# A change to a kernel

A Trainium2 kernel in Tile for eight cores. Each change is traced through the code before it is run; then its result is given, and at the end why.

## The inputs

From the reference program:

~~~python
D_MODEL = 1024
BATCH = 1
SEQ = 128
DEPTH = 2
DEC_BATCH = 1
DEC_SEQ = 512
PAST_LEN = 128
GRID_W = 64
N_MIXERS = 2
N_MLA = (DEPTH + 1) // 2
N_FOURIER = DEPTH // 2
N_HEADS = 8
QK_NOPE = 128
QK_ROPE = 64
V_DIM = 128
Q_LORA = 512
KV_LORA = 256
AXIS_FREQS = QK_ROPE // 4
ROPE_THETA = 10000.0
N_FGROUPS = 4
FGROUP_DIM = D_MODEL // N_FGROUPS
D_FF = 2816
N_MOD = 9
Q_BLOCK = 128
EPS = 1e-6
ATTN_SCALE = 1.0 / math.sqrt(QK_NOPE + QK_ROPE)
kernel_name = "mla_fnet_macaron_dit_step"
_drawn_inputs = setup_float32
def setup_float32(seed: int = 0) -> dict:
    key = jax.random.key(0)
    ks = jax.random.split(key, 24)
    f32 = jnp.float32
    D = D_MODEL
    nrm = lambda k, shape, s: (jax.random.normal(k, shape, f32) * s)
    return {
        "x_prompt": nrm(ks[0], (BATCH, SEQ, D), 1.0),
        "x_sample": nrm(ks[1], (DEC_BATCH, DEC_SEQ, D), 1.0),
        "cache_ckv": nrm(ks[2], (DEC_BATCH, N_MLA, PAST_LEN, KV_LORA), 1.0),
        "cache_kpe": nrm(ks[3], (DEC_BATCH, N_MLA, PAST_LEN, QK_ROPE), 1.0),
        "c": nrm(ks[4], (DEC_BATCH, D), 1.0),
        "c_ctx": nrm(ks[5], (D,), 1.0),
        "w_mod": nrm(ks[6], (DEPTH, D, N_MOD * D), 0.5 * D ** -0.5),
        "b_mod": nrm(ks[7], (DEPTH, N_MOD * D), 0.01),
        "norm_g": 1.0 + nrm(ks[8], (DEPTH, 3, D), 0.05),
        "ffn_wg": nrm(ks[9], (DEPTH, 2, D, D_FF), D ** -0.5),
        "ffn_wu": nrm(ks[10], (DEPTH, 2, D, D_FF), D ** -0.5),
        "ffn_wd": nrm(ks[11], (DEPTH, 2, D_FF, D), D_FF ** -0.5),
        "mla_w_dq": nrm(ks[12], (N_MLA, D, Q_LORA), D ** -0.5),
        "mla_q_norm": 1.0 + nrm(ks[13], (N_MLA, Q_LORA), 0.05),
        "mla_w_uq": nrm(ks[14], (N_MLA, Q_LORA, N_HEADS * (QK_NOPE + QK_ROPE)), Q_LORA ** -0.5),
        "mla_w_dkv": nrm(ks[15], (N_MLA, D, KV_LORA + QK_ROPE), D ** -0.5),
        "mla_kv_norm": 1.0 + nrm(ks[16], (N_MLA, KV_LORA), 0.05),
        "mla_w_ukv": nrm(ks[17], (N_MLA, KV_LORA, N_HEADS * (QK_NOPE + V_DIM)), KV_LORA ** -0.5),
        "mla_w_o": nrm(ks[18], (N_MLA, N_HEADS * V_DIM, D), (N_HEADS * V_DIM) ** -0.5),
        "fourier_w": nrm(ks[19], (N_FOURIER, D, D), D ** -0.5),
        "fourier_b": nrm(ks[20], (N_FOURIER, D), 0.01),
        "final_norm": 1.0 + nrm(ks[21], (D,), 0.05),
    }
def setup_float32(seed=0):
    import zlib
    import numpy as np
    out = dict(_drawn_inputs(seed))
    spreads = {}
    factors = {'cache_ckv': 6.644, 'cache_kpe': 8.0, 'b_mod': 3.95, 'mla_q_norm': 8.0, 'fourier_b': 8.0}
    for name, (base, spread) in spreads.items():
        noise = np.random.default_rng([zlib.crc32(name.encode()), seed]).standard_normal(out[name].shape)
        drawn = base * np.exp(spread * noise) if base else spread * noise
        out[name] = __import__('jax').numpy.asarray(drawn.astype(out[name].dtype))
    for name, factor in factors.items():
        out[name] = (out[name] * factor).astype(out[name].dtype)
    return out
def setup_inputs():
    return {k: jnp.asarray(v).astype(jnp.bfloat16) for k, v in setup_float32(0).items()}
~~~

## The kernel

This version passes the check below. Parts that the changes do not touch are left out, as marked.

~~~python
import math
import numpy as np
import ml_dtypes
from concourse import mybir, bass
BF = mybir.dt.bfloat16
F32 = mybir.dt.float32
HF = mybir.dt.float16
I32 = mybir.dt.int32
AF = mybir.ActivationFunctionType
OP = mybir.AluOpType
AX = mybir.AxisListType
ALL8 = ("core_a", "core_b", "hbm")
GROUPS = [list(range(8))]
D = 1024
EPS = 1e-6
RS_A, RS_B, RS_C = 0.3755185729625816, -3.334411152138097, 4.997395799114189
SCALE = 1.0 / math.sqrt(192.0)
SPLIT = [(16, 48), (48, 80)]
FF_M = [(0, 128), (128, 128), (256, 96)]
def input_shard_spec():
    return {
        "x_prompt": (None, ALL8, None),
        "x_sample": (None, ALL8, None),
        "ffn_wg": (None, None, None, ALL8),
        "ffn_wu": (None, None, None, ALL8),
        "ffn_wd": (None, None, ALL8, None),
        "mla_w_uq": (None, None, ALL8),
        "mla_w_ukv": (None, None, ALL8),
        "fourier_w": (None, None, ALL8),
        "fourier_b": (None, ALL8),
    }
# ... lines 32 to 74 left out
    def __init__(self):
        self.t = None
    def fire(self, t):
        self.t = t
class Order:
    def __init__(self, banks):
        self.free = {"PE": 0.0, "DVE": 0.0, "ACT": 0.0, "DMA": 0.0}
        self.lat = {"PE": 0.15, "DVE": 0.13, "ACT": 0.12, "DMA": 0.0}
        self.banks = banks
        self.tasks = []
        self.n = 0
        self.now = 0.0
    def spawn(self, gen, prio=5):
        self.n += 1
        task = [gen, prio, self.n, self.now, None, None, 0.0]
        self.tasks.append(task)
        self.step(task, None)
    def step(self, task, value):
        try:
            task[4] = task[0].send(value)
            while isinstance(task[4], tuple) and task[4][0] == "prio":
                task[1] = task[4][1]
                task[4] = task[0].send(None)
        except StopIteration:
            self.tasks.remove(task)
    def start_of(self, task):
        req, ready = task[4], task[3]
        if not (isinstance(req, tuple) and req[0] == task[5] and req[0] != "DVE"):
            ready += task[6]
        if isinstance(req, Ev):
            return None if req.t is None else max(ready, req.t)
        if isinstance(req, (int, float)):
            return ready + req
        if req[0] == "bank":
            return ready if self.banks[req[1]] else None
        return max(ready, self.free[req[0]])
    def tasks_left(self):
        return len(self.tasks) > 1
    def give(self, kind, bank):
        self.banks[kind].append(bank)
    def run(self):
        while self.tasks:
            best = None
            for task in self.tasks:
                s = self.start_of(task)
                if s is None:
                    continue
                pr = task[4][2] if isinstance(task[4], tuple) and len(task[4]) > 2 else task[1]
                key = (s + 0.04 * min(pr, 9), task[2], s)
                if best is None or key < best[0]:
                    best = (key, task)
# ... lines 126 to 138 left out
    def __init__(self, name, c0, c1, cond):
        self.name, self.c0, self.c1, self.cond = name, c0, c1, cond
        self.t = c1 - c0
        self.T = 8 * self.t
        self.e0, self.e1 = 8 * c0, 8 * c1
def _pe(cols, n=1):
    return ("PE", max(cols / 1950.0, 0.027 * n))
def _dve(n, fast=False):
    return ("DVE", 0.06 + n / (1920.0 if fast else 960.0))
def _act(n, ap=False):
    return ("ACT", 0.08 + n * 0.00072 + (0.09 if ap else 0.0))
def kernel(tc, ins, outs):
# ... lines 151 to 157 left out
    ET = mybir.EngineType
    with tc.sbuf_pool(name="const", bufs=1) as cp, \
# ... lines 160 to 163 left out
        od = Order({"s": [f"s{i}" for i in range(7)]})
        uid = [0]
        def tile_of(bank, name, dt=F32):
            n = 512
            uid[0] += 1
            return pp.tile([128, n if dt == F32 else 2 * n], dt, name=f"{name}_{uid[0]}_{int(od.now * 10)}", tag=bank, bufs=1)
        pace = [None]
        def mm(*a, **k):
            pace[0] = nc.tensor.matmul(*a, **k)
            return pace[0]
        recent = []
        def load(dst, src, paced=False):
            i = nc.sync.dma_start(out=dst, in_=src)
            n = depth()
            if paced and len(recent) >= n:
                tc.add_manual_dep(i.ins, recent[-n], sync_dep, reason="few loads in flight")
            recent.append(i.ins.name)
            if paced and pace[0] is not None:
                tc.add_manual_dep(i.ins, pace[0].ins.name, sync_dep, reason="stagger")
            return i
# ... lines 184 to 186 left out
            def send(cc, slots):
                return cc.remote_dma_broadcast_einops(dst, src, remote_sem=slots[0], local_sem=slots[1], **pattern)
# ... lines 189 to 196 left out
            def arrive():
                cc.wait_inc(slots[0], n, acquire=[dst])
                cc.wait_inc(slots[1], sent_inc, acquire_for_writing=[src])
            arrivals.append(arrive)
            return cc, slots[2:]
        def allgather(dst, src, stream, **k):
            return exchange(dst, src, stream, repeat="R p f -> S p R f", **k)
        def allgather_k(dst, src, stream, **k):
            return exchange(dst, src, stream, repeat="R p k t -> S p k R t", **k)
        def alltoall(dst, src, stream, **k):
            return exchange(dst, src, stream, rearrange="R p S f -> S p R f", **k)
        def alltoall_m(dst, src, stream, **k):
            return exchange(dst, src, stream, rearrange="R p m S t -> S p R m t", **k)
        pid = nc.sync.partition_id()
        PR = St("P", 0, 16, 0)
        S1 = St("A", SPLIT[0][0], SPLIT[0][1], 1)
        S2 = St("B", SPLIT[1][0], SPLIT[1][1], 1)
        ALL = [PR, S1, S2]
        consts = cp.tile([128, 256], BF, name="consts")
        ident = consts[:, 0:128]
        dupm = consts[:, 128:256]
        identh = cp.tile([128, 128], HF, name="identh")
        vt = cp.tile([128, 128], BF, name="vt")
        wmA = cp.tile([128, 8, 384], BF, name="wmA", tag="wmA")
        xin = cp.tile([80, 1024], BF, name="xin", tag="xin")
        bm = [cp.tile([72, 128], BF, name=f"bm{l}") for l in range(2)]
        ones = cp.tile([128, 128], BF, name="ones")
        i1024, i512, i256 = [cp.tile([128, 128], BF, name=f"i{n}") for n in (1024, 512, 256)]
        epsr = cp.tile([128, 32], BF, name="epsr")
        condT = cp.tile([128, 2, 8], HF, name="condT")
        modv = cp.tile([128, 2, 72, 2], F32, name="modv")
        bmT = cp.tile([128, 2, 72], F32, name="bmT")
        vecs = cp.tile([128, 64], F32, name="vecs")
        for st in ALL:
            st.nxt = st.via = None
            st.y = cp.tile([128, 8, st.t], F32, name=f"y{st.name}")
        gsv = cp.tile([128, 2, 3, 8, 2], F32, name="gsv")
        gav = cp.tile([128, 2, 3, 8, 2], F32, name="gav")
        gtn = cp.tile([128, 3, 8], F32, name="gtn")
        normg = vecs[:, 0:48].rearrange("p (l i k) -> p l i k", l=2, i=3)
        fing = vecs[:, 48:56]
        scr = cp.tile([128, 8], F32, name="scr")
        w_mod = ins["w_mod"]
        ev = {}
        def E(*k):
            return ev.setdefault(k, Ev())
        def fire(*k):
            E(*k).fire(od.now)
        flight = [Ev() for _ in range(8)]
        hot = [0]
        def heat(on=True):
            hot[0] += on
        def depth():
            return 8 if od.now < 16.0 else 2 if hot[0] else 5
        for e in flight:
            e.fire(0.0)
        def landed(*k):
            def later(e=flight[-1]):
                yield e
                yield 0.5
                fire(*k)
            od.spawn(later(), 9)
        def slot(us):
            yield flight[-depth()]
            e = Ev()
            flight.append(e)
            def move():
                yield 1.2
                yield ("DMA", us)
                yield 0.5
                e.fire(od.now)
            od.spawn(move(), 9)
        def xfer(us, hot_=False):
            arrive = arrivals.pop()
            yield 0.6
            yield ("DMA", us)
            yield 0.7
            arrive()
            hot[0] -= hot_
        W = {}
        def load_ffn(l, f, paced):
            wg = wp.tile([128, 8, 352], BF, name=f"wg{l}{f}", tag="wg")
            wu = wp.tile([128, 8, 352], BF, name=f"wu{l}{f}", tag="wu")
            wd = wp.tile([128, 3, 1024], BF, name=f"wd{l}{f}", tag="wd")
# ... lines 281 to 300 left out
        def loader():
# ... lines 302 to 308 left out
                     w_mod[0, 512 * h:512 * h + 512, bass.ds(pid * 384, 384)].rearrange("(k p) f -> p k f", p=128))
            load(bm[0][:], ins["b_mod"][0, :].rearrange("(b p) -> b p", p=128))
            load(vt[16:64, :], ins["norm_g"][:, :, :].rearrange("l i (k p) -> (l i k) p", p=128))
            load(vt[64:72, :], ins["final_norm"][:].rearrange("(k p) -> k p", p=128))
            load(vt[72:76, :], ins["mla_q_norm"][0, :].rearrange("(k p) -> k p", p=128))
            load(vt[76:78, :], ins["mla_kv_norm"][0, :].rearrange("(k p) -> k p", p=128))
            load(bm[1][:], ins["b_mod"][1, :].rearrange("(b p) -> b p", p=128))
            od.free["DMA"] = 6.2
            E("l0").fire(3.8)
            yield from load_ffn(0, 0, False)
            wm = cp.tile([128, 8, 768], BF, name="wmC", tag="wm")
            W["C"] = wm
            for h in range(8):
                yield from slot(0.6)
                load(wm[:, h, :], w_mod[0, h * 128:(h + 1) * 128, bass.ds(pid * 768 + 3072, 768)], True)
            landed("w", "C")
            wdq = cp.tile([128, 8, 896], BF, name="wdq", tag="wdq")
            W["dq"] = wdq
            sdq = ins["mla_w_dq"][0].rearrange("(k p) f -> p k f", p=128)
            sdkv = ins["mla_w_dkv"][0].rearrange("(k p) f -> p k f", p=128)
            for h in range(4):
                for k in range(2 * h, 2 * h + 2):
                    yield from slot(0.4)
                    load(wdq[:, k, 0:512], sdq[:, k, :], True)
                yield from slot(0.5)
                load(wdq[:, 2 * h:2 * h + 2, 512:832], sdkv[:, 2 * h:2 * h + 2, :], True)
            landed("w0", "dq")
            od.spawn(perm(wdq, 768, 8, "dq"), 4)
            wuq = cp.tile([128, 4, 256], BF, name="wuq")
            wukv = cp.tile([128, 2, 256], BF, name="wukv")
            ckn = cp.tile([128, 256], BF, name="ckn")
            kpn = cp.tile([128, 128], BF, name="kpn")
            cs = cp.tile([128, 640], HF, name="cs")
            W["uq"], W["ukv"], W["ckn"], W["kpn"], W["cs"] = wuq, wukv, ckn, kpn, cs
            for h in range(2):
                yield from slot(0.55)
                load(wuq[:, 2 * h:2 * h + 2, 0:192],
                     ins["mla_w_uq"][0, 256 * h:256 * h + 256, :].rearrange("(k p) f -> p k f", p=128), True)
            yield from slot(0.4)
            load(wukv[:], ins["mla_w_ukv"][0].rearrange("(k p) f -> p k f", p=128), True)
            yield from slot(0.2)
            load(ckn[:], ins["cache_ckv"][0, 0], True)
            yield from slot(0.1)
            load(kpn[:, 0:64], ins["cache_kpe"][0, 0], True)
            yield from slot(0.1)
            load(kpn[:, 64:128], ins["cache_kpe"][0, 0], True)
            yield from slot(0.5)
            load(cs[:], cs_d[:, :], True)
            landed("w0", "up")
            od.spawn(perm(wuq, 128, 4, "up"), 4)
            wo = cp.tile([128, 8, 1024], BF, name="wo", tag="wo")
            W["o"] = wo
            so = ins["mla_w_o"][0].rearrange("(k p) f -> p k f", p=128)
            for h in range(16):
                yield from slot(0.4)
                o = 512 * (h % 2)
                load(wo[:, h // 2, o:o + 512], so[:, h // 2, o:o + 512], True)
            landed("w", "o")
            yield from load_ffn(0, 1, True)
            wm = cp.tile([128, 8, 1152], BF, name="wmD", tag="wm")
            W["D"] = wm
            for h in range(16):
                yield from slot(0.45)
                load(wm[64 * (h % 2):64 * (h % 2) + 64, h // 2, :],
                     w_mod[1, h * 64:(h + 1) * 64, bass.ds(pid * 1152, 1152)], True)
            landed("w", "D")
            feat = cp.tile([128, 2, 2, 256], BF, name="feat", tag="xin")
            fw = cp.tile([128, 8, 128], BF, name="fw", tag="wmB")
            fb = cp.tile([128, 1], BF, name="fb")
            W["feat"], W["fw"], W["fb"] = feat, fw, fb
            for h in range(2):
                yield from slot(0.4)
                load(feat[:, h].rearrange("p k f -> p (k f)"), feat_d[:, 512 * h:512 * h + 512], True)
            for h in range(4):
                yield from slot(0.37)
                load(fw[:, 2 * h:2 * h + 2, :],
                     ins["fourier_w"][0, 256 * h:256 * h + 256, :].rearrange("(k p) f -> p k f", p=128), True)
            yield from slot(0.1)
            load(fb[:], ins["fourier_b"][0, :].unsqueeze(1), True)
            landed("w", "fo")
            for st in ALL:
                yield E("ffn", 0, 0, st.name)
            yield from load_ffn(1, 0, True)
            yield E("mod", "D")
            seq = cp.tile([128, 4352], BF, name="seq", tag="wm")
            W["seq"] = seq
            for h in range(8):
                yield from slot(0.43)
                load(seq[:, h * 544:(h + 1) * 544], seq_d[:, h * 544:(h + 1) * 544], True)
            landed("w", "seq")
            for st in ALL:
                yield E("ffn", 0, 1, st.name)
            yield from load_ffn(1, 1, True)
        def perm(w, base, kk, key):
            yield E("w0", key)
            src = w[:, :, base:base + 64].rearrange("p k (a h f) -> p k a h f", a=2, h=2)
            dst = w[:, :, base + 64:base + 128].rearrange("p k (a h f) -> p k a h f", a=2, h=2)
            for a_ in range(2):
                for h_ in range(2):
                    yield _dve(16 * kk)
                    nc.vector.tensor_copy(dst[:, :, a_, h_, :], src[:, :, a_, 1 - h_, :])
            fire("w", key)
            if key == "up":
                od.spawn(cache_kv(), 5)
        def mod_group(key, nb, l, b0, preps):
            yield E("w", key)
            wm = wmA if key == "A" else W[key]
            bank = yield ("bank", "s")
            mp = tile_of(bank, f"mp{key}")
            for b in range(nb):
                yield ("PE", 0.22)
                for k in range(8):
                    mm(mp[:, 2 * b:2 * b + 2], wm[:, k, b * 128:(b + 1) * 128], condT[:, :, k],
                       start=k == 0, stop=k == 7)
            msg = cp.tile([128, nb * 2], F32, name=f"mmsg{key}")
            fire("mod1", key)
            yield _dve(2 * nb)
            nc.vector.tensor_copy(msg[:], mp[:, 0:2 * nb])
            od.give("s", bank)
            got = cp.tile([128, 8, nb * 2], F32, name=f"mall{key}")
            allgather(got[:], msg[:], "m", lanes=36 if key == "A" else 0)
            yield from xfer(0.15)
            n = 8 * nb
            yield E("bm", l)
            yield _dve(2 * n)
            nc.vector.tensor_tensor(
                modv[:, l, b0:b0 + n, :], got[:].rearrange("p r (b c) -> p (r b) c", c=2),
                bmT[:, l, b0:b0 + n].unsqueeze(2).broadcast_to([128, n, 2]), op=OP.add)
            for kind, pl, n in preps:
                yield _dve(16)
                if kind == "s":
                    nc.vector.scalar_tensor_tensor(
                        gsv[:, pl, n], mod_view(pl, 3 * n + 1), 1.0,
                        normg[:, pl, n, :].unsqueeze(2).broadcast_to([128, 8, 2]), op0=OP.add, op1=OP.mult)
                else:
                    f = 1.0 if n == 1 else 0.5
                    nc.vector.tensor_scalar(gav[:, pl, n], mod_view(pl, 3 * n + 2), f, None, op0=OP.mult)
                    i = {(0, 0): 0, (0, 2): 1, (1, 0): 2}.get((pl, n))
                    if i is not None:
                        nc.vector.tensor_scalar(gtn[:, i], mod_view(pl, 3 * n + 2)[:, :, 1 if i == 0 else 0], 0.25,
                                                None, op0=OP.mult)
            fire("mod", key)
        def mod_view(l, i):
            return modv[:, l, 8 * i:8 * i + 8, :]
        def rsqrt_ops(x, n, tag, parts=128):
            t = kp.tile([128, n], F32, name=f"rt{tag}_{uid[0]}", tag="rt" + tag)
            r = kp.tile([128, n], F32, name=f"rr{tag}_{uid[0]}", tag="rr" + tag)
            uid[0] += 1
            t_, r_ = t[0:parts], r[0:parts]
            yield _dve(n)
            nc.vector.tensor_scalar(r_.bitcast(I32), x.bitcast(I32), -0.5, 1597463007.0,
                                    op0=OP.mult, op1=OP.add)
            yield _dve(n)
            nc.vector.tensor_tensor(t_, r_, r_, op=OP.mult)
            yield _dve(n)
            nc.vector.tensor_tensor(t_, t_, x, op=OP.mult)
            yield _dve(n)
            nc.vector.scalar_tensor_tensor(t_, t_, RS_B, t_, op0=OP.add, op1=OP.mult)
            yield _dve(n)
            nc.vector.scalar_tensor_tensor(r_, t_, RS_C, r_, op0=OP.add, op1=OP.mult)
            return r
        def square(st, k0, k1, sq):
            n = (k1 - k0) * st.t
            yield _act(n)
            nc.scalar.activation(sq[:, k0:k1, :], st.y[:, k0:k1, :], AF.Square)
        def rms(st, l, n, sq, scale_now=True):
            t, nm = st.t, st.name
            bank = yield ("bank", "s")
            mp = tile_of(bank, f"ms{nm}")
            yield 0.2
            yield ("PE", 0.25, 0)
            for k in range(8):
                if k == 4:
                    mm(mp[:, 0:t], ones[:], epsr[:, 0:t], start=False, stop=False)
                mm(mp[:, 0:t], i1024[:], sq[:, k, :], start=k == 0, stop=k == 7)
            u = kp.tile([128, 8, t], F32, name=f"u{nm}{l}{n}", tag=f"u{nm}")
            done = Ev()
            def scaled():
                for k in range(0, 8, 2):
                    yield _dve(2 * t)
                    nc.vector.tensor_tensor(u[:, k:k + 2, :], st.y[:, k:k + 2, :],
                                            gsv[:, l, n, k:k + 2, st.cond].unsqueeze(2).broadcast_to([128, 2, t]),
                                            op=OP.mult)
                done.fire(od.now)
            if scale_now:
                od.spawn(scaled(), 1)
            r = yield from rsqrt_ops(mp[:, 0:t], t, nm)
            od.give("s", bank)
            return r, u, done, scaled
        def norm_mod(st, l, n, sq):
            r, u, done, _ = yield from rms(st, l, n, sq)
            yield done
            return (yield from norm_end(st, l, n, r, u))
        def norm_end(st, l, n, r, u):
            t, nm = st.t, st.name
            h = kp.tile([128, 8, t], HF, name=f"h{nm}{l}{n}", tag=f"h{nm}")
            for k in (0, 4):
                yield _dve(4 * t)
                nc.vector.tensor_tensor(u[:, k:k + 4, :], u[:, k:k + 4, :],
                                        r[:].unsqueeze(1).broadcast_to([128, 4, t]), op=OP.mult)
            for k in (0, 4):
                yield _dve(4 * t)
                nc.vector.tensor_tensor(
                    h[:, k:k + 4, :], u[:, k:k + 4, :],
                    mod_view(l, 3 * n)[:, k:k + 4, st.cond].unsqueeze(2).broadcast_to([128, 4, t]), op=OP.add)
            return h
        def new_ha(st, l, f):
            return kp.tile([128, 8, st.T], HF, name=f"ha{st.name}{l}{f}", tag=f"ha{st.name}")
        def gather_h(st, h, l, f, ha=None, via=None):
            if ha is None:
                ha = new_ha(st, l, f)
            allgather(ha[:], h[:].rearrange("p k t -> p (k t)"), f"c{st.name}", via=via)
            W[("ha", l, f, st.name)] = ha[:].rearrange("p r (k t) -> p r k t", k=8)
            heat(st is S1 and f == 1)
            yield from xfer(st.T * 0.0057, st is S1 and f == 1)
            fire("ha", l, f, st.name)
        def new_sq(st):
            uid[0] += 1
            return kp.tile([128, 8, st.t], BF, name=f"sq{st.name}{uid[0]}", tag=f"sq{st.name}")
        def ffn(st, l, f, prio_next, tanh=False, pr=1):
            t, T, nm = st.t, st.T, st.name
            yield ("prio", pr)
            yield E("ha", l, f, nm)
            yield E("w", l, f)
            ha = W[("ha", l, f, nm)]
            wg, wu, wd = W[(l, f)]
            if tanh is None:
                tanh = E("ha", 0, 1, "A").t is None
            act = kp.tile([128, 3, T], BF, name=f"act{nm}{l}{f}", tag=f"act{nm}")
            silu = kp.tile([128, 3, T], F32, name=f"sl{nm}{l}{f}", tag=f"sl{nm}")
            def proj(dst, w, j):
                m0, ml = FF_M[j]
                for half in range(2):
                    yield _pe(4 * T, 4)
                    for k in range(4 * half, 4 * half + 4):
                        mm(dst[0:ml, :], w[:, k, m0:m0 + ml], ha[:, :, k, :], start=k == 0, stop=k == 7)
            def gate(src, j0, j1):
                ml = FF_M[j0][1]
                s_ = silu[0:ml, j0:j1, :].rearrange("p j t -> p (j t)")
                yield 0.15
                yield _act((j1 - j0) * T)
                if tanh:
                    nc.scalar.activation(s_, src[0:ml, :], AF.Tanh, scale=0.5)
                    yield _dve((j1 - j0) * T)
                    nc.vector.scalar_tensor_tensor(s_, s_, 1.0, src[0:ml, :], op0=OP.add, op1=OP.mult)
                else:
                    nc.scalar.activation(s_, src[0:ml, :], AF.Silu)
            def gated(up, j0, j1, banks, e):
                ml = FF_M[j0][1]
                yield 0.15
                yield _dve((j1 - j0) * T)
                nc.vector.tensor_tensor(act[0:ml, j0:j1, :].rearrange("p j t -> p (j t)"), up[0:ml, :],
                                        silu[0:ml, j0:j1, :].rearrange("p j t -> p (j t)"), op=OP.mult)
                for b_ in banks:
                    od.give("s", b_)
                yield 0.0
                e.fire(od.now)
            ready = [Ev(), Ev(), Ev()]
            urgent = st is S2 and (l, f) != (0, 1)
            b0 = yield ("bank", "s")
            g01 = tile_of(b0, f"g01{nm}")
            for j in range(2):
                yield from proj(g01[:, j * T:(j + 1) * T], wg, j)
            yield 0.0
            od.spawn(gate(g01[:, 0:2 * T], 0, 2), pr)
            b2 = yield ("bank", "s")
            gu2 = tile_of(b2, f"gu2{nm}")
            yield from proj(gu2[:, 0:T], wg, 2)
            yield 0.0
            od.spawn(gate(gu2[:, 0:T], 2, 3), pr)
            if T > 128:
                for j in range(2):
                    b1 = yield ("bank", "s")
                    u_ = tile_of(b1, f"u{j}{nm}")
                    yield from proj(u_[:, 0:T], wu, j)
                    yield 0.0
                    od.spawn(gated(u_[:, 0:T], j, j + 1, (b1,) if j == 0 else (b0, b1), ready[j]), pr)
            else:
                b1 = yield ("bank", "s")
                u01 = tile_of(b1, f"u01{nm}")
                for j in range(2):
                    yield from proj(u01[:, j * T:(j + 1) * T], wu, j)
                yield 0.0
                od.spawn(gated(u01[:, 0:2 * T], 0, 2, (b0, b1), ready[1]), pr)
                ready[0].fire(od.now)
            yield from proj(gu2[:, T:2 * T], wu, 2)
            yield 0.0
            od.spawn(gated(gu2[:, T:2 * T], 2, 3, (b2,), ready[2]), pr)
            halves = [Ev(), Ev()]
            rcs = [None, None]
            od.spawn(ffn_tail(st, l, f, halves, rcs), prio_next)
            mds = [kp.tile([128, 4, 8, t], BF, name=f"md{nm}{l}{f}{half}", tag=f"md{nm}{half}") for half in range(2)]
            per = 512 // T
            nbk = 8 // per
            outs_, bks, left, warm = {}, {}, [4, 4], [False, False]
            def evac(m, last):
                half, mm_ = m // 4, m % 4
                md = mds[half]
                i = m // per
                src = outs_[i][:, (m % per) * T:(m % per) * T + T].rearrange("p (s t) -> p s t", s=8)
                g = gtn[:, 2 * l + f, m:m + 1] if tanh else gav[:, l, 2 * f, m, st.cond:st.cond + 1]
                if urgent and not warm[half] and left[half] < 4:
                    warm[half] = True
                    heat()
                yield 0.15
                if mm_ == 1 or (mm_ == 3 and urgent):
                    yield _dve(T)
                    nc.vector.tensor_scalar(md[:, mm_, :, :], src, g, None, op0=OP.mult)
                else:
                    yield _act(T, True)
                    nc.scalar.mul(md[:, mm_, :, :], src, g)
                if last:
                    od.give("s", bks[i])
                left[half] -= 1
                if left[half] == 0:
                    yield 0.0
                    if st.via is None:
                        st.rc = [kp.tile([128, 8, 4, t], BF, name=f"rc{nm}{l}{f}{i_}", tag=f"rc{nm}{i_}")
                                 for i_ in range(2)]
                        st.nxt = after_ffn(st, l, f)
                        st.via = alltoall_m(st.rc[half][:], md[:], f"c{nm}", later=[st.rc[1 - half][:], st.nxt[:]])
                    else:
                        st.via = alltoall_m(st.rc[half][:], md[:], f"c{nm}", via=st.via)
                    rc = st.rc[half]
                    rcs[half] = rc[:].rearrange("p r m t -> p r (m t)")
                    yield from xfer(st.T * 0.0029, warm[half])
                    halves[half].fire(od.now)
            def down(m, jj):
                yield _pe(len(jj) * T, len(jj))
                o = outs_[m // per][:, (m % per) * T:(m % per) * T + T]
                for j in jj:
                    ml = FF_M[j][1]
                    mm(o, wd[0:ml, j, m * 128:(m + 1) * 128], act[0:ml, j, :], start=j == 0, stop=j == 2)
            yield E("wd", l, f)
            early = min(3, nbk)
            yield ready[0]
            yield ready[1]
            for i in range(nbk):
                if i == 0:
                    for i_ in range(early):
                        bks[i_] = yield ("bank", "s")
                        outs_[i_] = tile_of(bks[i_], f"o{nm}{i_}")
                        yield from down(i_ * per, (0, 1))
                    yield ready[2]
                elif i >= early:
                    bks[i] = yield ("bank", "s")
                    outs_[i] = tile_of(bks[i], f"o{nm}{i}")
                for q in range(per):
                    yield from down(i * per + q, (2,) if q == 0 and i < early else (0, 1, 2))
                yield 0.0
                for q in range(per):
                    od.spawn(evac(i * per + q, q == per - 1), pr)
            fire("ffn", l, f, nm)
        def delayed(gen, dt):
            yield dt
            yield from gen
        def reduce_pe(st, half, rc, sq):
            F = 4 * st.t
            bank = yield ("bank", "s")
            tot = tile_of(bank, f"rd{st.name}")
            yield _pe(8 * F, 8)
            for r in range(8):
                mm(tot[:, 0:F], ident, rc[:, r, :], start=r == 0, stop=r == 7)
            yield _dve(F)
            yk = st.y[:, 4 * half:4 * half + 4, :]
            nc.vector.tensor_tensor(yk, yk, tot[:, 0:F].rearrange("p (m t) -> p m t", m=4), op=OP.add)
            od.give("s", bank)
            yield from square(st, 4 * half, 4 * half + 4, sq)
        def reduce_half(st, half, rc, sq):
            t, nm = st.t, st.name
            F = 4 * t
            uid[0] += 1
            s1 = kp.tile([128, 4, F], BF, name=f"s1{nm}{uid[0]}", tag=f"s1{nm}{half}")
            s2 = kp.tile([128, 2, F], BF, name=f"s2{nm}{uid[0]}", tag=f"s2{nm}{half}")
            yield _dve(4 * F, True)
            nc.vector.tensor_tensor(s1[:], rc[:, 0:4, :], rc[:, 4:8, :], op=OP.add)
            yield _dve(2 * F, True)
            nc.vector.tensor_tensor(s2[:], s1[:, 0:2, :], s1[:, 2:4, :], op=OP.add)
            yk = st.y[:, 4 * half:4 * half + 4, :]
            for i in range(2):
                yield _dve(F)
                nc.vector.tensor_tensor(yk, yk, s2[:, i, :].rearrange("p (m t) -> p m t", m=4), op=OP.add)
            if sq is not None:
                yield from square(st, 4 * half, 4 * half + 4, sq)
        def through(st):
            got, st.nxt, via, st.via = st.nxt, None, st.via, None
            return got, via
        def after_ffn(st, l, f):
            t, nm = st.t, st.name
            if (l, f) == (0, 0):
                return kp.tile([128, 7, 8, t], HF, name=f"call{nm}", tag=f"ex{nm}")
            if (l, f) == (0, 1):
                return new_ha(st, 1, 0)
            if (l, f) == (1, 0):
                return kp.tile([128, 8, 8, t], HF, name=f"hp{nm}", tag=f"ex{nm}")
            return cp.tile([t, 8, 1024], BF, name=f"fa{nm}", tag={"P": "wo", "A": "wdq", "B": "wm"}[nm])
        def ffn_tail(st, l, f, halves, rcs):
            sq = new_sq(st)
            for half in range(2):
                yield halves[half]
                if st is S2 and (l, f) != (0, 1):
                    yield from reduce_pe(st, half, rcs[half], sq)
                else:
                    yield from reduce_half(st, half, rcs[half], sq)
            if (l, f) == (0, 0):
                yield from mla_pre(st, sq)
            elif (l, f) == (0, 1):
                yield E("mod", "D")
                h = yield from norm_mod(st, 1, 0, sq)
                yield from gather_h(st, h, 1, 0, *through(st))
            elif (l, f) == (1, 0):
                yield from fourier_pre(st, sq)
            else:
                yield from final(st, sq)
        qn = cp.tile([128, 640], HF, name="qn")
        q2 = cp.tile([128, 640], HF, name="q2")
        kn = cp.tile([128, 768], HF, name="kn")
        k2 = cp.tile([128, 768], HF, name="k2")
        vv = cp.tile([128, 768], HF, name="vv")
        ckT = cp.tile([128, 2, 128], BF, name="ckT")
        def cache_kv():
            ckn, kpn, wukv = W["ckn"], W["kpn"], W["ukv"]
            bank = yield ("bank", "s")
            cps = tile_of(bank, "cps", BF)
            yield ("PE", 0.25)
            for kk in range(2):
                nc.tensor.transpose(cps[:, kk * 128:(kk + 1) * 128], ckn[:, kk * 128:(kk + 1) * 128], ident)
            nc.tensor.transpose(cps[:, 256:384], kpn[:], ident)
            yield _act(256)
            nc.scalar.copy(ckT[:].rearrange("p k f -> p (k f)"), cps[:, 0:256])
            yield _act(128)
            nc.scalar.copy(k2[:, 640:768], cps[:, 256:384])
            od.give("s", bank)
            bank = yield ("bank", "s")
            kc = tile_of(bank, "kc")
            yield ("PE", 0.3)
            for kk in range(2):
                nc.tensor.matmul(kc[:, 0:128], wukv[:, kk, 0:128], ckT[:, kk, :], start=kk == 0, stop=kk == 1)
            for kk in range(2):
                nc.tensor.matmul(kc[:, 128:256], ckT[:, kk, :], wukv[:, kk, 128:256], start=kk == 0, stop=kk == 1)
            yield _act(128)
            nc.scalar.copy(kn[:, 640:768], kc[:, 0:128])
            yield _act(128)
            nc.scalar.copy(vv[:, 640:768], kc[:, 128:256])
            od.give("s", bank)
            fire("cache")
        def mla_pre(st, sq):
            t, nm = st.t, st.name
            yield E("mod", "C")
            h = yield from norm_mod(st, 0, 1, sq)
            yield E("w", "dq")
            wdq = W["dq"]
            bank = yield ("bank", "s")
            dq = tile_of(bank, f"dq{nm}")
            for m in range(7):
                yield ("PE", 0.23, 0) if st is PR else ("PE", 0.23)
                for k in range(8):
                    nc.tensor.matmul(dq[:, m * t:(m + 1) * t], wdq[:, k, m * 128:(m + 1) * 128], h[:, k, :],
                                     start=k == 0, stop=k == 7)
            sqa = kp.tile([128, 6, t], BF, name=f"sqa{nm}", tag=f"sq{nm}")
# ... lines 769 to 777 left out
            msg = kp.tile([128, 7, t], HF, name=f"msga{nm}", tag=f"msga{nm}")
            yield _act(t)
            nc.scalar.copy(msg[:, 6, :], dq[:, 6 * t:7 * t])
            tmp = kp.tile([128, 6, t], F32, name=f"tmpa{nm}", tag=f"u{nm}")
            done = Ev()
            def scaled():
                yield _dve(6 * t)
                nc.vector.tensor_tensor(tmp[:], dq[:, 0:6 * t].rearrange("p (m t) -> p m t", m=6),
                                        vecs[:, 56:62].unsqueeze(2).broadcast_to([128, 6, t]), op=OP.mult)
                done.fire(od.now)
# ... lines 788 to 803 left out
        def mla_up(st, cl):
            T, nm, e0, e1 = st.T, st.name, st.e0, st.e1
            wuq, wukv, cs = W["uq"], W["ukv"], W["cs"]
            def up(n, pe, evac):
                bank = yield ("bank", "s")
                q = tile_of(bank, f"{n}{nm}")
                yield pe[0]
                pe[1](q)
                yield evac[0]
                evac[1](q)
                od.give("s", bank)
            def prod(w, nk, c0, k0):
                def f(q):
                    for kk in range(nk):
                        nc.tensor.matmul(q[:, 0:T], w[:, kk, c0:c0 + 128], cl[:, k0 + kk, :],
                                         start=kk == 0, stop=kk == nk - 1)
                return f
            kr = kp.tile([128, T], HF, name=f"kr{nm}", tag=f"kr{nm}")
            yield _dve(T)
            nc.vector.tensor_tensor(kr[:], cl[:, 6, :], cs[:, e0:e1], op=OP.mult)
            def vnat(q):
                for i in range(T // 128):
                    for kk in range(2):
                        nc.tensor.matmul(q[:, i * 128:(i + 1) * 128], cl[:, 4 + kk, i * 128:(i + 1) * 128],
                                         wukv[:, kk, 128:256], start=kk == 0, stop=kk == 1)
# ... lines 829 to 841 left out
            def wrap(j):
                yield from j
                yield 0.0
                left[0] -= 1
                if left[0] == 0:
                    fire("up", nm)
            for j in jobs:
                od.spawn(wrap(j), {"P": 1, "A": 3, "B": 0}[nm])
            if st is PR:
# ... lines 851 to 855 left out
                nco = cp.tile([128, 320], BF, name="nco")
# ... lines 857 to 861 left out
        def attention(st, after):
            t, nm = st.t, st.name
            for e in after:
                yield e
            om = kp.tile([128, 8, t], HF, name=f"om{nm}", tag=f"om{nm}")
            nb = st.T // 128
            nr = 128 // t
            evs = []
            for blk in range(nb):
                e = Ev()
                evs.append(e)
                od.spawn(q_tile(st, blk, om, nr, e), {"P": 1, "A": 1, "B": 2}[nm])
            for e in evs:
                yield e
            rt = kp.tile([128, 8, t], HF, name=f"ro{nm}", tag=f"ro{nm}")
            ha = new_ha(st, 0, 1)
            via = alltoall(rt[:], om[:], f"c{nm}", later=[ha[:]])
            heat(st is S1)
            yield from xfer(0.2, st is S1)
            yield E("w", "o")
            wo = W["o"]
            bank = yield ("bank", "s")
            wp_ = tile_of(bank, f"wo{nm}")
            for m in range(8):
                yield ("PE", 0.23)
                for hd in range(8):
                    nc.tensor.matmul(wp_[:, m * t:(m + 1) * t], wo[:, hd, m * 128:(m + 1) * 128], rt[:, hd, :],
                                     start=hd == 0, stop=hd == 7)
            sq = new_sq(st)
            yield from add_gated(st, 0, wp_[:, 0:8 * t].rearrange("p (m t) -> p m t", m=8), sq)
            od.give("s", bank)
            h = yield from norm_mod(st, 0, 2, sq)
            yield from gather_h(st, h, 0, 1, ha, via)
        def add_gated(st, l, src, sq):
            t, nm = st.t, st.name
            tmp = kp.tile([128, 8, t], F32, name=f"ag{nm}{l}", tag=f"u{nm}")
# ... lines 898 to 908 left out
                    def sq0():
                        yield 0.1
                        yield from square(st, 0, 4, sq)
                        yield 0.0
                        first.fire(od.now)
# ... lines 914 to 916 left out
        def q_tile(st, blk, om, nr, done):
            t = st.t
            s = st.e0 // 128 + blk
            if st is PR:
                no, w0, nk = 1, 128, 1
                ko = [0]
# ... lines 923 to 927 left out
            mx = kp.tile([128, 8], F32, name=f"mx{s}", tag=f"mx{s}")
# ... lines 929 to 941 left out
            P = kp.tile([128, 640], HF, name=f"P{s}", tag=f"P{s}")
# ... lines 943 to 961 left out
            pT = kp.tile([128, 640], HF, name=f"pT{s}", tag=f"pT{s}")
# ... lines 963 to 977 left out
        G = cp.tile([128, 5, 256], BF, name="G")
        fbf = cp.tile([128, 1], F32, name="fbf")
        def fold():
            yield E("w", "fo")
            yield _dve(1)
            nc.vector.tensor_copy(fbf[:], W["fb"][:])
            wcs = cp.tile([128, 8, 256], BF, name="wcs", tag="wmA")
            W["wcs"] = wcs
            fwv = W["fw"][:].rearrange("p (g k) f -> p g k f", k=2)
            for cs_i in range(2):
                for m in range(2):
                    bank = yield ("bank", "s")
                    wps = tile_of(bank, f"wcs{cs_i}{m}")
                    yield _pe(1024)
                    for kk in range(2):
                        mm(wps[:, 0:512], W["feat"][:, cs_i, kk, m * 128:(m + 1) * 128], fwv[:, :, kk, :],
                           start=kk == 0, stop=kk == 1)
                    dst = wcs[:].rearrange("p (g k) f -> p g k f", k=2)[:, :, m, cs_i * 128:(cs_i + 1) * 128]
                    yield _act(512)
                    nc.scalar.copy(dst, wps[:, 0:512].rearrange("p (g f) -> p g f", g=4))
                    od.give("s", bank)
            fire("wcs")
# ... lines 1000 to 1023 left out
        def fourier(st):
# ... lines 1025 to 1027 left out
            fm = kp.tile([128, 8, t], BF, name=f"fm{nm}", tag=f"om{nm}")
            if st is PR:
                yield E("G", "P")
                bank = yield ("bank", "s")
# ... lines 1032 to 1051 left out
            rt = kp.tile([128, 8, t], BF, name=f"rf{nm}", tag=f"ro{nm}")
# ... lines 1053 to 1060 left out
        def final(st, sq):
# ... lines 1062 to 1069 left out
            zb = kp.tile([128, 8, t], BF, name=f"zb{nm}", tag=f"h{nm}")
# ... lines 1071 to 1073 left out
            def turned():
                for k in (0, 4):
                    yield _dve(4 * t)
                    nc.vector.tensor_tensor(zb[:, k:k + 4, :], st.y[:, k:k + 4, :],
                                            fing[:, k:k + 4].unsqueeze(2).broadcast_to([128, 4, t]), op=OP.mult)
                    yield ("PE", 0.3)
                    for k_ in range(k, k + 4):
                        nc.tensor.transpose(tp[0:t, k_ * 128:(k_ + 1) * 128], zb[:, k_, :], ident)
                done.fire(od.now)
            od.spawn(turned(), 1)
            r = yield from rsqrt_ops(mp[0:t, 0:1], 1, "f" + nm, t)
            od.give("s", ms_bank)
            yield done
            fo = kp.tile([t, 1024], BF, name=f"fo{nm}", tag=f"ha{nm}")
            yield _act(512, True)
            nc.scalar.mul(fo[:, 0:512], tp[0:t, 0:512], r[0:t, 0:1])
            yield _dve(512)
            nc.vector.tensor_scalar(fo[:, 512:1024], tp[0:t, 512:1024], r[0:t, 0:1], None, op0=OP.mult)
            od.give("s", bank)
            fa, via = through(st)
            allgather(fa[:], fo[:], f"c{nm}", via=via)
            yield from xfer(st.T * 0.0057)
            if st is PR:
                nc.sync.dma_start(out=outs[0][0, :, :].rearrange("(r j) f -> j r f", j=16), in_=fa[:])
            else:
                q0 = st.c0 - 16
                nc.sync.dma_start(out=outs[1][0, :, :].rearrange("(r q) f -> q r f", q=64)[q0:q0 + t], in_=fa[:])
        def start():
            yield _dve(8)
            nc.vector.memset(scr[:], 0.0)
            for w_, n in ((i1024, 1024), (i512, 512), (i256, 256)):
                nc.gpsimd.memset(w_[:], 1.0 / n)
            nc.gpsimd.memset(epsr[:], 0.0)
            rest = EPS
            for i in range(3):
                piece = float(ml_dtypes.bfloat16(rest))
                nc.gpsimd.memset(epsr[32 * i:32 * i + 1, :], piece)
                rest -= piece
            yield ("ACT", 1.4)
            nc.scalar.activation(scr[:, 0:1], scr[:, 1:2], AF.Silu)
            yield E("l0")
            yield _dve(128)
            nc.vector.memset(ones[:], 1.0)
            bank = yield ("bank", "s")
            vps = tile_of(bank, "vps", BF)
            yield ("PE", 0.1)
            nc.tensor.transpose(vps[:, 0:16], vt[0:16, :], ident[0:16, 0:16])
            yield _act(16)
            nc.scalar.activation(condT[:].rearrange("p c k -> p (c k)"), vps[:, 0:16], AF.Silu)
            od.give("s", bank)
            od.spawn(mod_group("A", 3, 0, 0, [("s", 0, 0), ("g", 0, 0)]), 0)
            od.spawn(vectors(), 2)
            od.spawn(residual(), 1)
        def vectors():
            yield 3.0
            bank = yield ("bank", "s")
            bps = tile_of(bank, "bps", BF)
            yield ("PE", 0.3)
            nc.tensor.transpose(bps[:, 0:72], bm[0][:], ident[0:72, 0:72])
            nc.tensor.transpose(bps[:, 128:206], vt[0:78, :], ident[0:78, 0:78])
            yield _dve(72)
            nc.vector.tensor_copy(bmT[:, 0, :], bps[:, 0:72])
            yield _dve(64)
            nc.vector.tensor_scalar(vecs[:, 0:62], bps[:, 144:206], RS_A, None, op0=OP.mult)
            fire("bm", 0)
            od.give("s", bank)
            yield _dve(128)
            nc.vector.tensor_copy(identh[:], ident)
            yield 6.0
            bank = yield ("bank", "s")
            bps = tile_of(bank, "bps1", BF)
            yield ("PE", 0.1)
            nc.tensor.transpose(bps[:, 0:72], bm[1][:], ident[0:72, 0:72])
            yield _dve(72)
            nc.vector.tensor_copy(bmT[:, 1, :], bps[:, 0:72])
            fire("bm", 1)
            od.give("s", bank)
        def residual():
            sqs = {}
            for h in range(2):
                bank = yield ("bank", "s")
                xp = tile_of(bank, "xp", BF)
                yield ("PE", 0.3)
                for k in range(4):
                    nc.tensor.transpose(xp[:, k * 80:k * 80 + 80], xin[:, (4 * h + k) * 128:(4 * h + k + 1) * 128],
                                        ident[0:80, 0:80])
                xv = xp[:, 0:320].rearrange("p (k t) -> p k t", k=4)
                for st in ALL:
                    yield _dve(4 * st.t)
                    nc.vector.tensor_copy(st.y[:, 4 * h:4 * h + 4, :], xv[:, :, st.c0:st.c1])
                od.give("s", bank)
            for i, st in enumerate(ALL):
                sqs[st] = new_sq(st)
                yield from square(st, 0, 8, sqs[st])
                od.spawn(first_h(st, sqs[st]), i)
        def first_h(st, sq):
            r, u, done, scaled = yield from rms(st, 0, 0, sq, scale_now=False)
            yield E("mod", "A")
            yield from scaled()
            h = yield from norm_end(st, 0, 0, r, u)
            if st is PR:
                fire("hP")
            yield from gather_h(st, h, 0, 0)
        def exp_table():
            yield ("ACT", 1.4)
            nc.scalar.activation(scr[:, 0:1], scr[:, 1:2], AF.Exp)
            fire("exp")
        def main():
            E("w", "A").fire(6.1)
            yield from ffn(PR, 0, 0, 4)
            yield from ffn(S1, 0, 0, 3)
            od.spawn(exp_table(), 1)
            od.spawn(prompt(), 5)
            yield from ffn(S2, 0, 0, 0, tanh=True)
            yield from ffn(S1, 0, 1, 2)
            yield from ffn(S2, 0, 1, 3)
            yield from ffn(S1, 1, 0, 3)
            yield from ffn(S2, 1, 0, 0)
            yield from ffn(S1, 1, 1, 3)
            yield from ffn(S2, 1, 1, 0)
        def prompt():
            yield from ffn(PR, 0, 1, 4, tanh=True, pr=5)
            yield from ffn(PR, 1, 0, 2, tanh=None, pr=1)
            yield from ffn(PR, 1, 1, 2, pr=1)
        od.spawn(loader(), 9)
        od.spawn(start(), 0)
        od.spawn(main(), 1)
        od.spawn(mod_group("C", 6, 0, 24, [("s", 0, 1), ("g", 0, 1), ("s", 0, 2), ("g", 0, 2)]), 0)
        od.spawn(mod_group("D", 9, 1, 0, [("s", 1, 0), ("g", 1, 0), ("s", 1, 1), ("g", 1, 1), ("s", 1, 2),
                                          ("g", 1, 2)]), 7)
        od.spawn(fold(), 7)
        od.spawn(attention(PR, [E("up", "P"), E("exp")]), 1)
        od.spawn(attention(S1, [E("cache"), E("up", "A"), E("up", "B")]), 1)
        od.spawn(attention(S2, [E("cache"), E("up", "A"), E("up", "B"), E("soft", "A")]), 2)
        for st in ALL:
            od.spawn(fourier(st), {"P": 2, "A": 1, "B": 2}[st.name])
        od.run()
~~~

## The check

Each version is built for the chip and then run in the instruction-level simulator with its race detector on. The run must end, and the outputs must be finite and agree with the reference within bounds. A version can fail by a data race, a semaphore race, a deadlock, NaN or inf, wrong values, a read of memory that it has not written, or a refusal by the build. The simulator fills memory that was never written with NaN and refuses most reads of bytes that still belong to an earlier tile. Tile gives a tile its slot at its first write; tiles of one tag take their slots in the order in which the code first writes them, while other ready work may be reordered; a deadlock over slots is found when the kernel is built.

## Change 1, to the kernel above

~~~diff
--- before.py
+++ after.py
@@ -409,7 +409,7 @@
                     nc.vector.tensor_copy(dst[:, :, a_, h_, :], src[:, :, a_, 1 - h_, :])
             fire("w", key)
             if key == "up":
-                od.spawn(cache_kv(), 5)
+                od.spawn(cache_kv(), 2)
         def mod_group(key, nb, l, b0, preps):
             yield E("w", key)
             wm = wmA if key == "A" else W[key]
@@ -601,7 +601,8 @@
             per = 512 // T
             nbk = 8 // per
             outs_, bks, left, warm = {}, {}, [4, 4], [False, False]
-            def evac(m, last):
+            unread = [per] * nbk
+            def evac(m):
                 half, mm_ = m // 4, m % 4
                 md = mds[half]
                 i = m // per
@@ -617,7 +618,8 @@
                 else:
                     yield _act(T, True)
                     nc.scalar.mul(md[:, mm_, :, :], src, g)
-                if last:
+                unread[i] -= 1
+                if unread[i] == 0:
                     od.give("s", bks[i])
                 left[half] -= 1
                 if left[half] == 0:
@@ -657,7 +659,7 @@
                     yield from down(i * per + q, (2,) if q == 0 and i < early else (0, 1, 2))
                 yield 0.0
                 for q in range(per):
-                    od.spawn(evac(i * per + q, q == per - 1), pr)
+                    od.spawn(evac(i * per + q), pr)
             fire("ffn", l, f, nm)
         def delayed(gen, dt):
             yield dt
@@ -1180,7 +1182,7 @@
             fire("exp")
         def main():
             E("w", "A").fire(6.1)
-            yield from ffn(PR, 0, 0, 4)
+            yield from ffn(PR, 0, 0, 0)
             yield from ffn(S1, 0, 0, 3)
             od.spawn(exp_table(), 1)
             od.spawn(prompt(), 5)
@@ -1192,7 +1194,7 @@
             yield from ffn(S1, 1, 1, 3)
             yield from ffn(S2, 1, 1, 0)
         def prompt():
-            yield from ffn(PR, 0, 1, 4, tanh=True, pr=5)
+            yield from ffn(PR, 0, 1, 1, tanh=True, pr=5)
             yield from ffn(PR, 1, 0, 2, tanh=None, pr=1)
             yield from ffn(PR, 1, 1, 2, pr=1)
         od.spawn(loader(), 9)
@@ -1200,7 +1202,7 @@
         od.spawn(main(), 1)
         od.spawn(mod_group("C", 6, 0, 24, [("s", 0, 1), ("g", 0, 1), ("s", 0, 2), ("g", 0, 2)]), 0)
         od.spawn(mod_group("D", 9, 1, 0, [("s", 1, 0), ("g", 1, 0), ("s", 1, 1), ("g", 1, 1), ("s", 1, 2),
-                                          ("g", 1, 2)]), 7)
+                                          ("g", 1, 2)]), 3)
         od.spawn(fold(), 7)
         od.spawn(attention(PR, [E("up", "P"), E("exp")]), 1)
         od.spawn(attention(S1, [E("cache"), E("up", "A"), E("up", "B")]), 1)
~~~

### Trace

1. The diff, in order.
 - `perm`: `cache_kv()` is spawned at priority 2 instead of 5. It writes `ckT` and columns 640:768 of `k2`, `kn`, `vv`, through two bank takes.
 - `ffn`: new list `unread = [per] * nbk`; `evac` loses the argument `last`.
 - `evac`: the bank `bks[i]` is given back when `unread[i]` reaches 0, not at the copy flagged last.
 - The spawn of `evac` drops its second argument.
 - `main`: the tail of `ffn(PR, 0, 0)` goes from priority 4 to 0.
 - `prompt`: the tail of `ffn(PR, 0, 1)` goes from 4 to 1; `pr=5` stays.
 - `mod_group("D", …)` goes from 7 to 3. It touches `wm` of tag "wm", `modv[:, 1]`, `gsv`, `gav`, `gtn`, stream "m".
 No tile shape, dtype or tag changes.

2. The counter with numbers. For S1 and S2, `t` = 32, `T` = 256, `per` = 2, `nbk` = 4, so `unread` = [2, 2, 2, 2]. For m = 0 and 1, `i = m // per` = 0; the first copy leaves 1, the second leaves 0 and gives `bks[0]`. Middle: m = 4, 5 use i = 2. Last: m = 6, 7 use i = 3. For PR, `T` = 128, `per` = 4, `nbk` = 2: m = 0..3 use i = 0, m = 4..7 use i = 1. Each bank is given exactly once. `i` is local to each generator and `unread` is local to each `ffn` call, so no stream counts another's copies.

3. Can the bank be given before some copy has been written into the program? `unread[i] -= 1` stands after `nc.vector.tensor_scalar(...)` or `nc.scalar.mul(...)`, with no yield between. Zero therefore means that all `per` reads are already traced. The next `tile_of` on that tag is first written after them, and Tile orders it behind every accessor. The old form could give the bank while a sibling on the other engine was still untraced; for mm_ = 1 the copy goes to VectorE while mm_ = 0 goes to ScalarE. The new form is the tighter one. Does any use of `last` remain? `if last:` is the only reader and it is replaced, and the only spawn of `evac` matches the new signature.

4. Does holding a bank longer exhaust the seven? Between its spawn and its give, `evac` yields 0.15 and one engine request, never a bank. So once its copies are spawned, an output bank is released without needing another. In `ffn`, a request for the third early bank holds two; `b0`, `b1`, `b2` are returned by `gated`, which asks for no bank either. Suppose main holds `g01` and `gu2` while prompt also holds two: three remain, and either taker proceeds. `rms`, `reduce_pe`, `mod_group` and `cache_kv` each hold one while requesting none; `cache_kv` gives its first before taking its second. How many `q_tile` holds is left out. No circular wait shows in the printed lines.

5. Collisions inside one bank: copies of m = 0 and m = 1 read one bank from ScalarE and VectorE. The Trainium skill's page on PSUM says two engines on the same bank and quadrant collide, reads against reads included. Both reads are of the one tile `outs_[i]`, and Tile serializes same-bank pairs of two engines within a tensor. This is ordered.

6. The exchange in `evac`. Whichever half empties first sees `st.via is None`, makes `st.rc` and `st.nxt`, and names the other half in `later`. The second uses `via=st.via`. `alltoall_m` appends one `arrive`, and `xfer` pops it before its first yield, so no other task's entry is taken. `left[half]` is untouched. The body of `exchange` is partly left out.

7. `cache_kv` sooner: are its inputs loaded? It is spawned in `perm` after `yield E("w0", "up")`, fired by `landed("w0", "up")`, which follows the loads of `wukv`, `ckn` and both halves of `kpn` in trace order. The priority does not move it ahead of that. Its writes to columns 640:768 are consumed behind `E("cache")` by S1 and S2.

8. `mod_group("D")` sooner. It still starts with `yield E("w", "D")` and waits for `E("bm", 1)` before reading `bmT[:, 1]`. Could its matmuls precede C's on the shared tag "wm"? wmD is loaded after dq, up, `wo` and `ffn(0, 1)`, while C runs at priority 0 as soon as wmC lands; C's priority has not moved. `seq`, the third user of "wm", waits for `E("mod", "D")`, so all reads of wmD are traced first. Stream "m" then carries A, C, D in the old order.

9. PR sooner: do weights or slots overtake? PR's `ffn(0, 1)` waits for `E("w", 0, 1)`. Its tail waits for `E("mod", "D")` before reading `gsv[:, 1, 0]`. `ffn(PR, 1, 0)` needs `load_ffn(1, 0)`, which the loader starts after `E("ffn", 0, 0, …)` of all three streams. In the tanh choice, `E("ha", 0, 1, "A").t is None` may now come out differently; if true, g is `gtn[:, 2, m]`, written by group D with column 0, PR's `cond`, and factor 0.25, matching (tanh+1)·x with the 0.5 gate.

10. Could `faP`, tag "wo", take the slot while S2's attention still has to read `wo`? `faP` is made in PR's `ffn(1, 1)`, which waits for `E("w", 1, 1)`. The loader reaches `load_ffn(1, 1)` only after `E("ffn", 0, 1, "B")`, which S2 fires after its attention and gather. All `wo` matmuls are therefore traced before it. `faA` on "wdq" has the same guard. `faB` on "wm" follows `seq`, read by `fourier`; PR's part of that only moves earlier by its raised tails.

11. PR's tail at 0 in `mla_pre`: it waits for `E("mod", "C")` and `E("w", "dq")`. The wait that covers `wuq` before `mla_up` is in left-out lines; nothing printed shows it missing. Per-stream tags (sqP, uP, hP, haP, exP) are taken within PR's own chain, so reordering between streams does not swap them. Paced loads depend only on instructions already traced, so these edges point backwards.

12. Weighing. Apart from the tanh choice in step 9, no changed line alters a value, an operand or a space total. The riskiest access is the reuse of `bks[i]` after the counted copies, closed by `unread[i] -= 1` standing behind the traced read. What remains is a tag or bank order in unseen lines that the new priorities could upset. The forecast is a pass.

Verdict before the run: it passes the check (chance of passing: 85 in 100).

### Result

The version passed the check.

## Why change 1 passed

A near version deadlocked:

~~~text
concourse.bass_interp.DeadlockException: Deadlock detected!
Tile sc4_100_715_1689 (needed by I-1691, InstMatmult from kernel.py::172) is waiting for a slot of tag 's4' of pool 'ps' (bufs=1); all of that tag's slots are held by oP0_88_640_1496.
If the tiles on a line above must be live at the same time, raise bufs= for their tag or give some of them another tag.
Core 0, ins I-1692, InstMatmult from kernel.py::172 deadlocked waiting for instruction I-1691, InstMatmult from kernel.py::172 to start in instruction I-1692
Core 0, ins I-1695, InstDMACopy from kernel.py::176 deadlocked waiting for instruction I-1692, InstMatmult from kernel.py::172 to complete in instruction I-1695
[cut]
~~~

From that version to this one:

~~~diff
--- before.py
+++ after.py
@@ -602,5 +602,6 @@
             nbk = 8 // per
             outs_, bks, left, warm = {}, {}, [4, 4], [False, False]
-            def evac(m, last):
+            unread = [per] * nbk
+            def evac(m):
                 half, mm_ = m // 4, m % 4
                 md = mds[half]
@@ -618,5 +619,6 @@
                     yield _act(T, True)
                     nc.scalar.mul(md[:, mm_, :, :], src, g)
-                if last:
+                unread[i] -= 1
+                if unread[i] == 0:
                     od.give("s", bks[i])
                 left[half] -= 1
@@ -658,5 +660,5 @@
                 yield 0.0
                 for q in range(per):
-                    od.spawn(evac(i * per + q, q == per - 1), pr)
+                    od.spawn(evac(i * per + q), pr)
             fire("ffn", l, f, nm)
         def delayed(gen, dt):
~~~

The fragile place is the return of an output bank in `evac`. Every pool tag s0 to s6 has `bufs=1`, so the next tile on a bank waits for every reader of the old one. The code's own rule decides: `od.give("s", bks[i])` must follow the last traced read. `unread[i] -= 1` stands after each copy with no yield between, so zero means all `per` reads are in the program.

The near version differs only in these lines and gave the bank at the copy spawned with `q == per - 1`. The message says sc4 waits for tag 's4', held by oP0. For PR, `per` is 4 and bank 0 serves m = 0 to 3. PR is never `urgent`, so m = 3, the flagged one, goes to ScalarE while m = 1 goes to VectorE. The tasks are separate, and a busy VectorE lets m = 3 be traced first. sc4's first write then precedes a read of oP0 in code order; likely that read is m = 1 and sits behind work that needs sc4. The message is cut and names no such read.

The flag also stood in the passing kernel. There, likely, the estimated times and old priorities traced the flagged copy last; no printed line enforced it.

On a chip. No chip run of this version is shown, and a pass in the simulator leaves that open.

The trace in hindsight. The forecast was right. Step 3 decided it: it asked whether the give can precede an untraced sibling, found that the old form allowed this, and closed it with the counter; step 2's counts support it (per 2 and nbk 4 for S1 and S2, per 4 and nbk 2 for PR). 

Step 4's bank count leaves out `q_tile`, where sc4 is likely made. Step 8's order of C before D leans on priority, step 10's `faB` on the unprinted body of `fourier`, and step 11 on an unseen wait for `wuq`. The pass settles these for this build's schedule only; no run of the counter under other priorities is shown.

To carry over. When several spawned copies on different engines share one PSUM bank and priorities change, check that the bank is returned after the last copy actually traced, by a count, and not at the copy that was spawned last.
